# A change to a kernel

A Trainium2 kernel in Tile. Each change is traced through the code before it is run; then its result is given, and at the end why.

## The inputs

From the reference program:

~~~python
D_MODEL = 1024
BATCH = 1
SEQ = 512
DEPTH = 2
N_EVEN = (DEPTH + 1) // 2
N_ODD = DEPTH // 2
POOL_WINDOWS = (2, 4, 8, 16)
N_POOL_GROUPS = len(POOL_WINDOWS)
POOL_DIM = D_MODEL // 2
POOL_GROUP = POOL_DIM // N_POOL_GROUPS
HEAD_DIM = 64
N_HEADS = (D_MODEL // 2) // HEAD_DIM
N_KV_HEADS = 2
GQ = N_HEADS // N_KV_HEADS
Q_DIM = N_HEADS * HEAD_DIM
KV_DIM = N_KV_HEADS * HEAD_DIM
WINDOW = 128
BLOCK = 128
ROPE_THETA = 10000.0
MIX_IN_DIM = POOL_DIM + Q_DIM + 2 * KV_DIM
MIX_OUT_DIM = POOL_DIM + Q_DIM
MAX_POS_OFFSET = 1024
SSM_EXPAND = 2
SSM_D_INNER = SSM_EXPAND * D_MODEL
SSM_HEAD_DIM = 64
SSM_HEADS = SSM_D_INNER // SSM_HEAD_DIM
SSM_GROUPS = 8
SSM_STATE = 128
SSM_CONV = 4
SSM_CHUNK = 128
SSM_CONV_DIM = SSM_D_INNER + 2 * SSM_GROUPS * SSM_STATE
SSM_IN_DIM = SSM_D_INNER + SSM_CONV_DIM + SSM_HEADS
D_FF = 2816
FFN_CONV = 3
NORM_EPS = 1e-6
SSM_NORM_EPS = 1e-5
kernel_name = "hybrid_pool_swa_ssd_convffn"
~~~

The reference program's inputs, by name, type and shape:

~~~text
x: float32 [1, 512, 1024]
positions: int32 [1, 512]
norm_mix: float32 [2, 1024]
norm_ffn: float32 [2, 1024]
norm_final: float32 [1024]
mix_w_in: float32 [1, 1024, 1280]
pool_w: float32 [1, 4, 128, 128]
pool_scale: float32 [1, 512]
attn_sinks: float32 [1, 8]
mix_w_out: float32 [1, 1024, 1024]
ssm_w_in: float32 [1, 1024, 6176]
ssm_conv_w: float32 [1, 4, 4096]
ssm_conv_b: float32 [1, 4096]
ssm_dt_bias: float32 [1, 32]
ssm_A_log: float32 [1, 32]
ssm_D: float32 [1, 32]
ssm_norm: float32 [1, 2048]
ssm_w_out: float32 [1, 2048, 1024]
ffn_w_up: float32 [2, 1024, 5632]
ffn_conv_w: float32 [2, 3, 5632]
ffn_conv_b: float32 [2, 5632]
ffn_w_down: float32 [2, 2816, 1024]
~~~

## The kernel

This version passes the check below. Parts that the changes do not touch are left out, as marked.

~~~python
import math
from contextlib import ExitStack
import numpy as np
import concourse.bacc as bacc
import concourse.bass as bass
import concourse.tile as tile
from concourse import mybir
from concourse._compat import with_exitstack
from concourse.bass_utils import run_bass_kernel_spmd
F32 = mybir.dt.float32
F32R = mybir.dt.float32r
I32 = mybir.dt.int32
# ... lines 13 to 17 left out
P = 128
T = 512
NB = T // P
D = 1024
KD = D // P
# ... lines 23 to 26 left out
GROUPS = 8
POOL_WINDOWS = (2, 4, 8, 16)
EPS = 1e-6
SSM_EPS = 1e-5
C_NMIX = 0
C_NFFN = 16
C_NFIN = 32
C_PSC = 40
C_FW = 44
C_FB = C_FW + 2 * 3 * 44
C_SW = C_FB + 2 * 44
C_SB = C_SW + 4 * 32
C_SNW = C_SB + 32
C_SD = C_SNW + 16
NPAR = C_SD + 16
K_ID = 0
K_TRI = 128
K_ONE = 256
K_MASK = 384
K_INVF = 640
K_CNT = 641
# ... lines 48 to 54 stand in the diff
PI_C2 = 0.0019350051879882812
PI_C3 = 3.0199159795074593e-07
PI_LIM = 3.1415925
@with_exitstack
def trunk_kernel(ctx: ExitStack, tc: tile.TileContext, io):
    nc = tc.nc
    V, A, G, PE = nc.vector, nc.scalar, nc.gpsimd, nc.tensor
    cp = ctx.enter_context(tc.tile_pool(name="cp", bufs=1))
    wp = ctx.enter_context(tc.tile_pool(name="wp", bufs=2))
    sp = ctx.enter_context(tc.tile_pool(name="sp", bufs=2))
    tp = ctx.enter_context(tc.tile_pool(name="tp", bufs=2))
    pp = ctx.enter_context(tc.tile_pool(name="pp", bufs=2, space=PSUM))
    dp = ctx.enter_context(tc.tile_pool(name="dp", bufs=1, space=DRAM))
    uid = [0]
    def nm(s):
        uid[0] += 1
        return f"{s}{uid[0]}"
    def at(tag="A", dt=F32R):
        return sp.tile([P, T], dt, tag="A", name=nm("a"), bufs=16)
    def ct(dt=F32):
        return sp.tile([P, T], dt, tag="C", name=nm("c"), bufs=16)
    def bt(dt=F32R):
        return sp.tile([P, 4, T], dt, tag="B", name=nm("b"), bufs=4)
    def t2(tag, bufs, dt=F32):
        return tp.tile([P, T], dt, tag=tag, name=nm(tag), bufs=bufs)
    def mm():
        return pp.tile([P, T], F32, tag="mm", name=nm("mm"), bufs=4)
    def aux():
        return pp.tile([P, T], F32, tag="aux", name=nm("ax"), bufs=2)
    def yps2():
        return pp.tile([P, 2, T], F32, tag="yp", name=nm("yp"), bufs=1)
    x = cp.tile([P, KD, T], F32, name="x")
    par = cp.tile([P, NPAR], F32, name="par")
    con = cp.tile([P, NCON], F32, name="con")
    row = cp.tile([P, 72], F32, name="row")
    nc.sync.dma_start(par[:, :C_NFFN], io["par"][:, :C_NFFN])
    nc.sync.dma_start(x[:, 0, :], io["xT"][:, 0, :])
    idle = t2("sq", 2)
    V.memset(idle[:], 1.0)
    first = tp.tile([P, 1], F32, tag="first", name="first", bufs=1)
    V.memset(first[:], 1.0)
    A.activation(first[:], first[:], AF.Copy)
    ips = aux()
    for _ in range(WARMUP):
        PE.matmul(ips[:], lhsT=idle[:, P : 2 * P], rhs=idle[:], start=True, stop=True)
    ident = con[:, K_ID : K_ID + P]
    tri = con[:, K_TRI : K_TRI + P]
    swap = con[:, K_ROT : K_ROT + P]
    ones = con[:, K_ONE : K_ONE + P]
    def pc(c):
        return par[:, c : c + 1]
    def load_split(src, kt=8, cols=P):
        w = wp.tile([P, 8, P], F32, tag="w", name=nm("w"), bufs=3)
        h = wp.tile([P, 8, P], F32R, tag="wh", name=nm("wh"), bufs=3)
        l = wp.tile([P, 8, P], F32R, tag="wl", name=nm("wl"), bufs=3)
        nc.sync.dma_start(w[:, :kt, :cols], src)
        A.activation(h[:, :kt, :cols], w[:, :kt, :cols], AF.Copy)
        V.tensor_tensor(out=l[:, :kt, :cols], in0=w[:, :kt, :cols],
                        in1=h[:, :kt, :cols].bitcast(F32), op=ALU.subtract)
        return h, l
    def gemm(ps, ws, kt, rh, rl, first=True, last=True, ts=slice(0, T)):
        h, l = ws
        for k in range(kt):
# ... lines 118 to 123 stand in the diff
                               op0=ALU.mult, op1=ALU.subtract)
    class Stat:
        def __init__(self, count, width=T, lanes=(G,), late=0):
            self.n, self.w, self.lanes, self.late = 0, width, lanes, count - late
            self.parts = []
        def add(self, src):
            w = self.w
            lane = self.n % len(self.lanes)
            self.n += 1
            if len(self.parts) <= lane or self.n > self.late:
                sq = t2("X" if self.n > self.late + 1 else "sacc", 2)
                A.activation(sq[:, :w], src, AF.Square)
                self.parts.append(sq)
            else:
# ... lines 138 to 145 stand in the diff
                    PE.matmul(ps[:, c : c + 1], lhsT=part[:, c * P : (c + 1) * P], rhs=ones[:, 0:1],
                              start=i == 0, stop=i == len(self.parts) - 1)
            sm = tp.tile([P, 4, NB], F32, tag="rt", name=nm("rt"), bufs=2)
            v, s, r, q = (sm[:, i, :nb] for i in range(4))
            V.tensor_scalar(v, ps[:, 0:nb], 1.0 / dim, eps, op0=ALU.mult, op1=ALU.add)
            A.activation(s, v, AF.Sqrt)
            V.reciprocal(r, s)
# ... lines 153 to 167 stand in the diff
        def split(self, k):
            h, l = at(), at()
            split_scaled(x[:, k, :], pc(self.wcol0 + k), h[:], l[:])
            self.hs.append(h[:])
            self.ls.append(l[:])
        def square(self, k):
            self.stat.add(x[:, k, :])
        def tile(self, k):
            self.split(k)
            self.square(k)
    def add_residual(n, ps, rb=None):
        if rb is not None:
            t = t2("p", 3)
            V.tensor_tensor(out=t[:], in0=ps[:], in1=rb[:], op=ALU.mult)
            V.tensor_tensor(out=x[:, n, :], in0=x[:, n, :], in1=t[:], op=ALU.add)
        else:
            V.tensor_tensor(out=x[:, n, :], in0=ps[:], in1=x[:, n, :], op=ALU.add)
    def scaled(ps, rb, out):
        V.tensor_tensor(out=out, in0=ps, in1=rb[:], op=ALU.mult)
    def conv(src, dst, taps, b):
        A.activation(dst, src, AF.Identity, scale=pc(taps[-1]), bias=pc(b))
        for s in range(1, len(taps)):
            V.scalar_tensor_tensor(out=dst[:, s:], in0=src[:, : T - s], scalar=pc(taps[-1 - s]),
                                   in1=dst[:, s:], op0=ALU.mult, op1=ALU.add)
    def finish_out(down, nj, kh, kl):
        H = T // 2
        warm = tp.tile([P, 1], F32, tag="warm", name="warm", bufs=1)
        A.activation(warm[:], ones[:, 0:1], AF.Sqrt)
        ws = []
        for n in range(KD):
            w = wp.tile([P, 8, P], F32, tag="w", name=nm("w"), bufs=3)
            nc.sync.dma_start(w[:, :nj, :], down[n])
            hl = []
            for q in range(2):
                h, l = ((ct(F32R) if n >= KD // 2 else at()).rearrange("p (k m) -> p k m", k=4) for _ in range(2))
                wq = w[:, 4 * q : 4 * q + 4, :]
                A.activation(h, wq, AF.Copy)
                V.tensor_tensor(out=l, in0=wq, in1=h.bitcast(F32), op=ALU.subtract)
                hl.append((h, l))
            ws.append(hl)
        def run(ts):
            w = ts.stop - ts.start
            stat = Stat(KD, w, late=1)
            for n in range(KD):
                ps = mm()
                for q in range(2):
                    gemm(ps[:, :w], ws[n][q], 4, kh[4 * q :], kl[4 * q :], first=q == 0, last=q == 1, ts=ts)
                V.tensor_tensor(out=x[:, n, ts], in0=ps[:, :w], in1=x[:, n, ts], op=ALU.add)
                stat.add(x[:, n, ts])
            return stat
        body, rest = slice(0, H), slice(H, T)
        rb, _ = run(body).finish(D, EPS)
        stat = run(rest)
        for k in range(KD):
            V.scalar_tensor_tensor(out=x[:, k, body], in0=x[:, k, body], scalar=pc(C_NFIN + k),
                                   in1=rb[:, :H], op0=ALU.mult, op1=ALU.mult)
            nc.sync.dma_start(io["out"][k * P : (k + 1) * P, body], x[:, k, body])
        os = [tp.tile([P, 4, H], F32, tag="X", name=nm("o"), bufs=2) for _ in range(2)]
        for k in range(KD):
            A.activation(os[k // 4][:, k % 4, :], x[:, k, rest], AF.Copy, scale=pc(C_NFIN + k))
        pb, _ = stat.finish(D, EPS, copy=False)
        out = io["out"].rearrange("(k p) t -> p k t", p=P)
        for k in range(0, KD, 2):
            o = os[k // 4][:, k % 4 : k % 4 + 2, :]
            V.tensor_tensor(out=o, in0=o, in1=pb[:, :H].unsqueeze(1).to_broadcast([P, 2, H]), op=ALU.mult)
            nc.sync.dma_start(out[:, k : k + 2, rest], o)
    def ffn(layer, cur, nxt):
        rb, _ = cur.stat.finish(D, EPS)
        up, down = io["wup"], io["wdn"]
        for part, (j0, nj) in enumerate(FF_PARTS):
            kh, kl = [], []
            if part % 2 == 0 and layer == 0 or part % 2 == 1 and layer == 1:
                for j in range(nj):
                    kh.append(ct(F32R)[:])
                    kl.append(ct(F32R)[:])
            else:
                for q in range((nj + 3) // 4):
                    h4, l4 = bt(), bt()
                    for i in range(min(4, nj - 4 * q)):
                        kh.append(h4[:, i, :])
                        kl.append(l4[:, i, :])
            for jj in range(nj):
                j = j0 + jj
                cc = []
                for half in range(2):
                    f = half * NF + j
                    ws = load_split(up[layer, f])
                    ps = mm()
                    gemm(ps[:], ws, KD, cur.hs, cur.ls)
                    p = t2("p", 3)
                    scaled(ps[:], rb, p[:])
                    c = t2("acc", 3)
                    w0 = C_FW + layer * 132 + f
                    conv(p[:], c[:], (w0, w0 + 44, w0 + 88), C_FB + layer * 44 + f)
                    cc.append(c)
                u, g = cc
                A.activation(g[:], g[:], AF.Silu)
                V.tensor_tensor(out=u[:], in0=u[:], in1=g[:], op=ALU.mult)
                A.activation(kh[jj], u[:], AF.Copy)
                V.tensor_tensor(out=kl[jj], in0=u[:], in1=kh[jj].bitcast(F32), op=ALU.subtract)
            if part == len(FF_PARTS) - 1 and nxt is None:
                finish_out(down[layer, :, :, j0 : j0 + nj, :], nj, kh, kl)
                return
            for n in range(KD):
                ws = load_split(down[layer, n, :, j0 : j0 + nj, :], nj)
                ps = mm()
                gemm(ps[:], ws, nj, kh, kl)
# ... lines 275 to 281 stand in the diff
        phase, shift, sign = (con[:, K_PH + i : K_PH + i + 1] for i in range(3))
        V.tensor_copy(ang[:], pos[:])
        V.tensor_scalar(ang[:], ang[:], con[:, K_INVF : K_INVF + 1], 0.0, op0=ALU.mult, op1=ALU.add)
        V.tensor_scalar(n[:], ang[:], INV2PI, phase, op0=ALU.mult, op1=ALU.add)
        V.tensor_scalar(n[:], n[:], MAGIC, MAGIC, op0=ALU.add, op1=ALU.subtract)
        V.scalar_tensor_tensor(out=r[:], in0=n[:], scalar=-PI_C1, in1=ang[:], op0=ALU.mult, op1=ALU.add)
        V.scalar_tensor_tensor(out=r[:], in0=n[:], scalar=-PI_C2, in1=r[:], op0=ALU.mult, op1=ALU.add)
        V.scalar_tensor_tensor(out=r[:], in0=n[:], scalar=-PI_C3, in1=r[:], op0=ALU.mult, op1=ALU.add)
# ... lines 290 to 295 stand in the diff
            t = t2("L", 3)
            for head in range(2):
                nc.sync.dma_start(t[64 * head : 64 * head + 64, :], r[64 * half : 64 * half + 64, :])
            res.append(t)
        return res
# ... lines 301 to 331 stand in the diff
                G.tensor_copy(dst[:, :sh], src[:, :sh])
                G.tensor_tensor(out=dst[:, sh:], in0=src[:, sh:], in1=src[:, : T - sh], op=ALU.add)
# ... lines 334 to 381 stand in the diff
            V.tensor_tensor(out=es, in0=row[:, 64:72], in1=m, op=ALU.subtract)
            A.activation(es, es, AF.Exp)
            for i in range(8):
                si = sms[i][:, k0:]
                A.activation(si, si, AF.Exp, bias=neg[:, i : i + 1], accum_out=l[:, i : i + 1])
            V.tensor_tensor(out=l, in0=l, in1=es, op=ALU.add)
            V.reciprocal(r, l)
# ... lines 389 to 435 stand in the diff
        nc.sync.dma_start(wd[:], io["wdt"])
        wn = par[:, C_NMIX + 8 : C_NMIX + 16].unsqueeze(2).to_broadcast([P, KD, NH])
        V.tensor_tensor(out=wd[:], in0=wd[:], in1=wn, op=ALU.mult)
        dfm = mm()
        for k in range(KD):
            q = slice(k % 4 * NH, k % 4 * NH + NH)
            PE.matmul(dfm[q, :], lhsT=wd[:, k, :], rhs=x[:, k, :], start=k < 4, stop=k >= 4)
        dfs = t2("p", 3)
        A.activation(dfs[:], dfm[:], AF.Copy)
        dps = aux()
        for c in range(NB):
            PE.transpose(dps[:, c * P : (c + 1) * P], dfs[:, c * P : (c + 1) * P], ident)
        sd = cp.tile([P, 7, P], F32, name="sd")
        dt, av, acs, dec, dbc, e1, e2 = (sd[:, i, :] for i in range(7))
        def v3(a):
            return a.rearrange("p (c h) -> p c h", h=NH)
        V.reduce_sum(v3(dt), dps.rearrange("p (c q h) -> p c h q", c=NB, q=4), axis=AX.X)
        V.tensor_tensor(out=v3(dt), in0=v3(dt), in1=rt.unsqueeze(2).to_broadcast([P, NB, NH]), op=ALU.mult)
        V.tensor_tensor(out=v3(dt), in0=v3(dt), in1=row[:, 0:NH].unsqueeze(1).to_broadcast([P, NB, NH]),
                        op=ALU.add)
        A.activation(e1, dt, AF.Abs)
        A.activation(e1, e1, AF.Exp, scale=-1.0)
        V.tensor_scalar(e2, e1, 2.0, 0.0, op0=ALU.add, op1=ALU.add)
        V.reciprocal(e2, e2)
        V.tensor_tensor(out=e1, in0=e1, in1=e2, op=ALU.mult)
        V.tensor_tensor(out=e2, in0=e1, in1=e1, op=ALU.mult)
        V.tensor_scalar(av, e2, 1.0 / 17.0, 0.0, op0=ALU.mult, op1=ALU.add)
        for d in (15.0, 13.0, 11.0, 9.0, 7.0, 5.0, 3.0):
            V.scalar_tensor_tensor(out=av, in0=av, scalar=1.0 / d, in1=e2, op0=ALU.add, op1=ALU.mult)
        V.scalar_tensor_tensor(out=av, in0=av, scalar=1.0, in1=e1, op0=ALU.add, op1=ALU.mult)
        V.tensor_scalar(e1, dt, 0.0, 0.0, op0=ALU.max, op1=ALU.add)
        V.scalar_tensor_tensor(out=dt, in0=av, scalar=2.0, in1=e1, op0=ALU.mult, op1=ALU.add)
        ea = tp.tile([P, NH], F32, tag="ea", name="ea", bufs=1)
        A.activation(ea[:], row[:, NH : 2 * NH], AF.Exp)
        V.scalar_tensor_tensor(out=v3(av), in0=v3(dt), scalar=-1.0,
                               in1=ea[:].unsqueeze(1).to_broadcast([P, NB, NH]), op0=ALU.mult, op1=ALU.mult)
        ps = aux()
        PE.matmul(ps[:, 0:P], lhsT=tri, rhs=av, start=True, stop=True)
        PE.matmul(ps[:, P : 2 * P], lhsT=ones, rhs=av, start=True, stop=True)
        PE.matmul(ps[:, 2 * P : 3 * P], lhsT=av, rhs=tri, start=True, stop=True)
        V.tensor_copy(acs, ps[:, 0:P])
        V.tensor_tensor(out=dec, in0=ps[:, P : 2 * P], in1=acs, op=ALU.subtract)
        A.activation(dec, dec, AF.Exp)
        A.activation(dbc, ps[:, P : 2 * P], AF.Exp)
# ... lines 480 to 482 left out
        stat = Stat(16)
        y4 = [bt(F32) for _ in range(4)]
        yv = [y4[i // 4][:, i % 4, :] for i in range(16)]
        def project(t):
            ws = load_split(io["wsi"][t])
            ps = mm()
            gemm(ps[:], ws, KD, cur.hs, cur.ls)
            return ps
        def project_conv(t, dst):
            ps = project(t)
            p = t2("p", 3)
            scaled(ps[:], rb, p[:])
            c = t - 16
            conv(p[:], dst, tuple(C_SW + 32 * i + c for i in range(4)), C_SB + c)
            A.activation(dst, dst, AF.Silu)
        for g in range(GROUPS):
            zs, xs = [], []
            for i in range(2):
                ps = project(2 * g + i)
                z = ct()
                scaled(ps[:], rb, z[:])
                A.activation(z[:], z[:], AF.Silu)
# ... lines 505 to 512 left out
            pb = aux()
# ... lines 514 to 517 left out
            X = tp.tile([P, NB, 4, 64], F32, tag="X", name=nm("X"), bufs=2)
            XD = tp.tile([P, 3, 4, 64], F32, tag="XD", name=nm("XD"), bufs=1)
            dt4, dec4 = (v3(a)[:, :, 4 * g : 4 * g + 4].unsqueeze(3) for a in (dt, dec))
            for t in range(2):
# ... lines 522 to 524 left out
                hs = slice(2 * t, 2 * t + 2)
                V.tensor_tensor(out=X[:, :, hs, :], in0=px.rearrange("p (c h d) -> p c h d", c=NB, h=2),
                                in1=dt4[:, :, hs, :].to_broadcast([P, NB, 2, 64]), op=ALU.mult)
            G.tensor_tensor(out=XD[:], in0=X[:, 0:3], in1=dec4[:, 0:3].to_broadcast([P, 3, 4, 64]),
                            op=ALU.mult)
            pcb = aux()
            for c in range(NB):
                cs = slice(c * P, (c + 1) * P)
                PE.matmul(pcb[:, cs], lhsT=Bt[:, cs], rhs=Ct[:, cs], start=True, stop=True)
            cb = ct()
            V.tensor_tensor(out=cb.rearrange("p (c l) -> p c l", c=NB),
                            in0=pcb.rearrange("p (c l) -> p c l", c=NB),
                            in1=tri.unsqueeze(1).to_broadcast([P, NB, P]), op=ALU.mult)
            Y2 = yps2()
            Y = [Y2[:, t, :] for t in range(2)]
            prev = None
            for c in range(NB):
                cs = slice(c * P, (c + 1) * P)
                h0 = c * NH + 4 * g
                R = tp.tile([P, 4, P], F32, tag="R", name=nm("R"), bufs=3)
                nc.sync.dma_start(R[:], scr[h0 : h0 + 4, :].partition_broadcast(P))
                L = tp.tile([P, 4, P], F32, tag="L", name=nm("L"), bufs=3)
                for r in range(4):
                    V.tensor_scalar(L[:, r, :], R[:, r, :], acs[:, h0 + r : h0 + r + 1], 0.0,
                                    op0=ALU.subtract, op1=ALU.min)
                A.activation(L[:], L[:], AF.Exp)
                V.tensor_tensor(out=L[:], in0=L[:], in1=cb[:, cs].unsqueeze(1).to_broadcast([P, 4, P]),
                                op=ALU.mult)
                if c:
                    A.activation(R[:], R[:], AF.Exp)
                    G.tensor_tensor(out=R[:], in0=R[:], in1=Ct[:, cs].unsqueeze(1).to_broadcast([P, 4, P]),
                                    op=ALU.mult)
                yr = [Y2[(r % 2) * 64 : (r % 2) * 64 + 64, r // 2, cs] for r in range(4)]
                for r in range(4):
                    PE.matmul(yr[r], lhsT=X[:, c, r, :], rhs=L[:, r, :], start=True, stop=c == 0)
                if c:
                    for r in range(4):
                        PE.matmul(yr[r], lhsT=prev[:, r, :], rhs=R[:, r, :], start=False, stop=True)
                if c < NB - 1:
                    pst = aux()[:, :256].rearrange("p (r d) -> p r d", r=4)
                    PE.matmul(pst, lhsT=Bk[:, cs], rhs=XD[:, c], start=True, stop=True)
                    new = tp.tile([P, 4, 64], F32, tag="S", name=nm("S"), bufs=3)
                    if c == 0:
                        V.tensor_copy(new[:], pst)
                    else:
                        for r in range(4):
                            V.scalar_tensor_tensor(out=new[:, r, :], in0=prev[:, r, :],
                                                   scalar=dbc[:, h0 + r : h0 + r + 1], in1=pst[:, r, :],
                                                   op0=ALU.mult, op1=ALU.add)
                    prev = new
            for t in range(2):
                f = 2 * g + t
                V.scalar_tensor_tensor(out=yv[f], in0=xs[t][:], scalar=pc(C_SD + f), in1=Y[t],
                                       op0=ALU.mult, op1=ALU.add)
                V.tensor_tensor(out=yv[f], in0=yv[f], in1=zs[t][:], op=ALU.mult)
                stat.add(yv[f])
        kh, kl = [], []
        for f in range(16):
            h, l = (at(), at()) if f < 8 else (ct(F32R), ct(F32R))
            split_scaled(yv[f], pc(C_SNW + f), h[:], l[:])
            kh.append(h[:])
            kl.append(l[:])
        rb2 = None
        for n in range(KD):
            ps = mm()
            for half in range(2):
                ws = load_split(io["wso"][n, :, 8 * half : 8 * half + 8, :])
                gemm(ps[:], ws, 8, kh[8 * half :], kl[8 * half :], first=half == 0, last=half == 1)
            if rb2 is None:
                rb2, _ = stat.finish(2 * D, SSM_EPS)
# ... lines 595 to 631 stand in the diff
def _constants():
    c = np.zeros((P, NCON), np.float32)
    i = np.arange(P)
    c[:, K_ID : K_ID + P] = np.eye(P)
    c[:, K_TRI : K_TRI + P] = i[:, None] <= i[None, :]
    c[:, K_ROT : K_ROT + P] = np.eye(P)[i ^ 32]
    c[:, K_PH] = np.where(i < 64, 0.25, 0.0)
    c[:, K_PH + 1] = np.where(i < 64, 0.5 * math.pi, 0.0)
    c[:, K_PH + 2] = np.where((i >= 64) & (i % 64 < 32), -1.0, 1.0)
    c[:, K_ONE : K_ONE + P] = 1.0
    rel = i[:, None] + P - np.arange(2 * P)[None, :]
    c[:, K_MASK : K_MASK + 256] = np.where((rel >= 0) & (rel < P), 0.0, -1e30)
    inv = (10000.0 ** (-np.arange(0, 64, 2) / 64.0)).astype(np.float32)
    c[:, K_INVF] = inv[i % 32]
    t = np.arange(16)
    for g, w in enumerate(POOL_WINDOWS):
        c[:, K_CNT + 16 * g : K_CNT + 16 * (g + 1)] = w / np.minimum(t + 1, w)
    return c
def _tiled(w):
    k, n = w.shape
    return np.ascontiguousarray(w.reshape(k // P, P, n // P, P).transpose(2, 1, 0, 3))
def _cols(v):
    return v.reshape(-1, P).T
def _layout(i):
    i = {k: np.asarray(v) for k, v in i.items()}
    a = {}
    a["xT"] = np.ascontiguousarray(i["x"][0].T.reshape(KD, P, T).transpose(1, 0, 2))
    a["pos"] = np.ascontiguousarray(i["positions"].reshape(1, T))
# ... lines 660 to 662 left out
    a["wmi"] = _tiled(i["mix_w_in"][0][:, cols])
    wmo = _tiled(i["mix_w_out"][0][np.concatenate([np.arange(512), 512 + qcols])])
    a["wmo"] = np.ascontiguousarray(wmo.reshape(4, 2, P, 2, 4, P).transpose(3, 0, 2, 1, 4, 5).reshape(2, 4, P, 8, P))
    a["poolw"] = np.ascontiguousarray(i["pool_w"][0].transpose(1, 0, 2))
    wsi = i["ssm_w_in"][0]
    a["wsi"] = _tiled(wsi[:, : 6144])
    a["wdt"] = np.ascontiguousarray(wsi[:, 6144:].reshape(KD, P, NH).transpose(1, 0, 2))
# ... lines 670 to 672 left out
    par = [_cols(i["norm_mix"]), _cols(i["norm_ffn"]), _cols(i["norm_final"]), _cols(i["pool_scale"]),
           _cols(i["ffn_conv_w"]), _cols(i["ffn_conv_b"]), _cols(i["ssm_conv_w"]), _cols(i["ssm_conv_b"]),
           _cols(i["ssm_norm"]), _cols(np.repeat(i["ssm_D"].reshape(-1), 64))]
    a["par"] = np.ascontiguousarray(np.concatenate(par, axis=1))
    a["row"] = np.concatenate([i["ssm_dt_bias"].reshape(-1), i["ssm_A_log"].reshape(-1),
                               i["attn_sinks"].reshape(-1)]).reshape(1, 72)
    a["con"] = _constants()
    return a
def kernel(**inputs):
    arrays = _layout(inputs)
    nc = bacc.Bacc("TRN2", target_bir_lowering=False, num_devices=1)
    io = {k: nc.dram_tensor(k, v.shape, mybir.dt.from_np(v.dtype), kind="ExternalInput").ap()
          for k, v in arrays.items()}
    io["out"] = nc.dram_tensor("out", (D, T), F32, kind="ExternalOutput").ap()
    with tile.TileContext(nc, schedule_with_timeline_sim=True) as tc:
        trunk_kernel(tc, io)
    r = run_bass_kernel_spmd(nc, [arrays], core_ids=[0])
    return np.ascontiguousarray(r.results[0]["out"].T)[None]
~~~

## The check

Each version is built for the chip and then run in the instruction-level simulator with its race detector on. The run must end, and the outputs must be finite and agree with the reference within bounds. A version can fail by a data race, a semaphore race, a deadlock, NaN or inf, wrong values, a read of memory that it has not written, or a refusal by the build. The simulator fills memory that was never written with NaN and refuses most reads of bytes that still belong to an earlier tile. Tile gives a tile its slot at its first write; tiles of one tag take their slots in the order in which the code first writes them, while other ready work may be reordered; a deadlock over slots is found when the kernel is built.

## Change 1, to the kernel above

~~~diff
--- before.py
+++ after.py
@@ -48,7 +48,12 @@
 K_PH = K_CNT + 64
 K_ROT = K_PH + 3
 NCON = K_ROT + P
+PE_ENGINE = mybir.EngineType.PE
 WARMUP = 3
+HURRY = 3000
+SCORES_AT = ((56, 62), (66, 70), (75, 79), (88, 92))
+ATTEND_AT = ((84,), (95, 98), (102, 105), (108, 111))
+POOL_AT = (89, 85, 81, 76)
 INV2PI = 1.0 / (2.0 * math.pi)
 MAGIC = 12582912.0
 PI_C1 = 6.28125
@@ -118,6 +123,39 @@
             PE.matmul(ps, lhsT=h[:, k, :], rhs=rh[k][:, ts], start=first and k == 0, stop=False)
             PE.matmul(ps, lhsT=h[:, k, :], rhs=rl[k][:, ts], start=False, stop=False)
             PE.matmul(ps, lhsT=l[:, k, :], rhs=rh[k][:, ts], start=False, stop=last and k == kt - 1)
+    class Line:
+        def __init__(self, start=0):
+            self.n, self.steps, self.sides = start, [], []
+        def product(self, ws, kt, hs, ls, done, part=lambda w: w):
+            got = {}
+            def step(k):
+                if k == 0:
+                    got["ps"], got["ws"] = mm(), [part(w) for w in ws()]
+                gemm(got["ps"][:], [w[:, k : k + 1, :] for w in got["ws"]], 1, hs[k:], ls[k:],
+                     first=k == 0, last=k == kt - 1)
+                if k == kt - 1:
+                    done(got["ps"])
+            self.steps += [(lambda k=k: step(k)) for k in range(kt)]
+        def at(self, pos, fn):
+            self.sides.append((pos, len(self.sides), fn))
+        def run(self):
+            todo = sorted(self.sides, key=lambda s: s[:2])
+            for i, step in enumerate(self.steps):
+                while todo and todo[0][0] <= self.n + i:
+                    todo.pop(0)[2]()
+                step()
+            for _, _, fn in todo:
+                fn()
+    def ahead(loads):
+        ready = []
+        def more():
+            if loads:
+                ready.append(loads.pop(0)())
+        more()
+        def take():
+            more()
+            return ready.pop(0)
+        return take
     def split_scaled(src, wcol, h, l):
         A.activation(h, src, AF.Copy, scale=wcol)
         V.scalar_tensor_tensor(out=l, in0=src, scalar=wcol, in1=h.bitcast(F32),
@@ -138,8 +176,8 @@
                 sq, acc = t2("sq", 2), self.parts[lane]
                 A.activation(sq[:, :w], src, AF.Square)
                 self.lanes[lane].tensor_tensor(out=acc[:, :w], in0=acc[:, :w], in1=sq[:, :w], op=ALU.add)
-        def finish(self, dim, eps, copy=True):
-            w, nb = self.w, self.w // P
+        def sums(self, dim, eps):
+            nb = self.w // P
             ps = aux()
             for c in range(nb):
                 for i, part in enumerate(self.parts):
@@ -153,15 +191,21 @@
             V.scalar_tensor_tensor(out=q, in0=r, scalar=-0.5, in1=r, op0=ALU.mult, op1=ALU.mult)
             V.tensor_tensor(out=q, in0=q, in1=v, op=ALU.mult)
             V.scalar_tensor_tensor(out=r, in0=q, scalar=1.5, in1=r, op0=ALU.add, op1=ALU.mult)
+            return r
+        def spread(self, r, copy=True):
+            w, nb = self.w, self.w // P
             pb = aux()
             for c in range(nb):
                 PE.matmul(pb[:, c * P : (c + 1) * P], lhsT=r[:, c : c + 1].to_broadcast([P, P]), rhs=ident,
                           start=True, stop=True)
             if not copy:
-                return pb, r
+                return pb
             rb = t2("rb", 1)
             A.activation(rb[:, :w], pb[:, :w], AF.Copy)
-            return rb, r
+            return rb
+        def finish(self, dim, eps, copy=True):
+            r = self.sums(dim, eps)
+            return self.spread(r, copy), r
     class Next:
         def __init__(self, wcol0, lanes=(G,)):
             self.wcol0, self.stat, self.hs, self.ls = wcol0, Stat(KD, lanes=lanes), [], []
@@ -275,7 +319,7 @@
                 add_residual(n, ps)
                 if part == len(FF_PARTS) - 1:
                     nxt.tile(n)
-    def rope_tables(rb):
+    def rope_angles():
         pos = t2("p", 3, I32)
         nc.sync.dma_start(pos[:], io["pos"].partition_broadcast(P))
         ang, n, r = t2("acc", 3), t2("p", 3), t2("L", 3)
@@ -290,6 +334,8 @@
         V.tensor_scalar(r[:], r[:], shift, PI_LIM, op0=ALU.add, op1=ALU.min)
         V.tensor_scalar(r[:], r[:], -PI_LIM, 0.0, op0=ALU.max, op1=ALU.add)
         A.activation(r[:], r[:], AF.Sin, scale=sign)
+        return r
+    def rope_tables(r, rb):
         V.tensor_tensor(out=r[:], in0=r[:], in1=rb[:], op=ALU.mult)
         res = []
         for half in range(2):
@@ -301,31 +347,51 @@
     def mixer(cur, nxt, first_ps):
         poolw = tp.tile([P, 4, P], F32, tag="R", name="poolw", bufs=3)
         nc.sync.dma_start(poolw[:], io["poolw"])
-        rb, rt = cur.stat.finish(D, EPS)
         hp, lp, ha, la = bt(), bt(), bt(), bt()
-        def project(t):
-            if t < len(first_ps):
-                return first_ps[t]
-            ps = mm()
-            gemm(ps[:], load_split(io["wmi"][t]), KD, cur.hs, cur.ls)
-            return ps
-        def unrotated(t):
-            ps = project(t)
+        line = Line(2 * KD)
+        take = ahead([lambda t=t: load_split(io["wmi"][t]) for t in (2, 3, 4, 5, 9, 8, 7, 6)]
+                     + [lambda h=h, n=n: load_split(io["wmo"][h, n]) for h in range(2) for n in range(4)])
+        scale, tables, ub, po = {}, [], {}, {}
+        def unrotated(ps):
             f, s = ct(), ct()
             A.activation(f[:], ps[:], AF.Copy)
             for b in range(4):
                 G.dma_start(s[32 * b : 32 * b + 32, :], f[32 * (b ^ 1) : 32 * (b ^ 1) + 32, :])
             return f, s
         def rotate(f, s):
+            cos, sin = tables
             G.tensor_tensor(out=f[:], in0=f[:], in1=cos[:], op=ALU.mult)
             V.tensor_tensor(out=s[:], in0=s[:], in1=sin[:], op=ALU.mult)
             V.tensor_tensor(out=f[:], in0=f[:], in1=s[:], op=ALU.add)
-            return f
-        def pool(g, w):
-            ps = project(6 + g)
-            ub = ct()
-            scaled(ps[:], rb, ub[:])
-            src = ub
+        raw = [unrotated(first_ps[0])]
+        vf = t2("p", 3)
+        vt = tp.tile([P, 3, 4, 64], F32, tag="XD", name="vt", bufs=1).rearrange("p a b c -> p (a b c)")
+        A.activation(vf[:], first_ps[1][:], AF.Copy)
+        angles = rope_angles()
+        def sums():
+            scale["rt"] = cur.stat.sums(D, EPS)
+        def spread():
+            scale["rb"] = cur.stat.spread(scale["rt"])
+            tables.extend(rope_tables(angles, scale["rb"]))
+            rotate(*raw[0])
+        def values():
+            pv = aux()
+            for c in range(NB):
+                PE.transpose(pv[:, c * P : (c + 1) * P], vf[:, c * P : (c + 1) * P], ident)
+            for c in range(NB):
+                A.activation(vt[:, c * P : (c + 1) * P], pv[:, c * P : (c + 1) * P], AF.Copy,
+                             scale=scale["rt"][:, c : c + 1])
+        def query(ps):
+            raw.append(unrotated(ps))
+            if tables:
+                rotate(*raw[-1])
+            else:
+                late.append(raw[-1])
+        late = []
+        def pooled(g, ps):
+            ub[g] = t2("R", 3) if g >= 2 else t2("L", 3) if g else ct()
+            scaled(ps[:], scale["rb"], ub[g][:])
+            src = ub[g]
             for m in range(g + 1):
                 sh = 1 << m
                 dst = t2("acc", 3)
@@ -334,48 +400,38 @@
                 src = dst
             V.tensor_tensor(out=src[:, :16], in0=src[:, :16],
                             in1=con[:, K_CNT + 16 * g : K_CNT + 16 * (g + 1)], op=ALU.mult)
-            V.scalar_tensor_tensor(out=ub[:], in0=src[:], scalar=1.0 / w, in1=ub[:],
+            V.scalar_tensor_tensor(out=ub[g][:], in0=src[:], scalar=1.0 / POOL_WINDOWS[g], in1=ub[g][:],
                                    op0=ALU.mult, op1=ALU.subtract)
-            po = aux()
-            PE.matmul(po[:], lhsT=poolw[:, g, :], rhs=ub[:], start=True, stop=True)
-            split_scaled(po[:], pc(C_PSC + g), hp[:, g, :], lp[:, g, :])
-        raw = [unrotated(0)]
-        ps = project(1)
-        vf, vt = t2("p", 3), ct()
-        A.activation(vf[:], ps[:], AF.Copy)
-        raw += [unrotated(t) for t in range(2, 6)]
-        cos, sin = rope_tables(rb)
-        k, *q = [rotate(*r) for r in raw]
-        for g in range(2):
-            pool(g, POOL_WINDOWS[g])
-        pv = aux()
-        for c in range(NB):
-            PE.transpose(pv[:, c * P : (c + 1) * P], vf[:, c * P : (c + 1) * P], ident)
-        for c in range(NB):
-            A.activation(vt[:, c * P : (c + 1) * P], pv[:, c * P : (c + 1) * P], AF.Copy, scale=rt[:, c : c + 1])
+        def pool_map(g):
+            ps = aux()
+            PE.matmul(ps[:], lhsT=poolw[:, g, :], rhs=ub[g][:], start=True, stop=True)
+            split_scaled(ps[:], pc(C_PSC + g), hp[:, g, :], lp[:, g, :])
         mask = con[:, K_MASK : K_MASK + 256]
-        def scores(n):
+        blocks = []
+        def scores(n, jj):
+            if jj == 0:
+                blocks.append(({}, tp.tile([P, 5, 8], F32, tag="st", name=nm("st"), bufs=3)))
+            sms, st = blocks[n]
             k0 = 0 if n else P
             keys = slice(n * P + k0 - P, (n + 1) * P)
-            sms = {}
-            st = tp.tile([P, 5, 8], F32, tag="st", name=nm("st"), bufs=3)
-            for jj in range(2):
-                ss = [mm().rearrange("p (j k) -> p j k", j=2) for _ in range(2)]
+            ss = yps2().rearrange("p s (j k) -> p s j k", j=2)
+            for j in range(2):
+                for p in range(2):
+                    rows = slice(64 * p, 64 * p + 64)
+                    PE.matmul(ss[:, p, j, k0:], lhsT=raw[1 + 2 * jj + j][0][rows, n * P : (n + 1) * P],
+                              rhs=raw[0][0][rows, keys], start=True, stop=True)
+            for p in range(2):
+                sm = (t2("p", 3) if n == 2 and jj else ct()).rearrange("p (j k) -> p j k", j=2)
                 for j in range(2):
-                    for p in range(2):
-                        rows = slice(64 * p, 64 * p + 64)
-                        PE.matmul(ss[p][:, j, k0:], lhsT=q[2 * jj + j][rows, n * P : (n + 1) * P],
-                                  rhs=k[rows, keys], start=True, stop=True)
-                for p in range(2):
-                    sm = ct().rearrange("p (j k) -> p j k", j=2)
-                    for j in range(2):
-                        i = 4 * p + 2 * jj + j
-                        V.tensor_tensor_reduce(out=sm[:, j, k0:], in0=ss[p][:, j, k0:], in1=mask[:, k0:],
-                                               scale=0.125, scalar=row[:, 64 + i : 65 + i], op0=ALU.add,
-                                               op1=ALU.max, accum_out=st[:, 0, i : i + 1])
-                        sms[i] = sm[:, j, :]
-            return sms, st
-        def soften(n, sms, st):
+                    i = 4 * p + 2 * jj + j
+                    V.tensor_tensor_reduce(out=sm[:, j, k0:], in0=ss[:, p, j, k0:], in1=mask[:, k0:],
+                                           scale=0.125, scalar=row[:, 64 + i : 65 + i], op0=ALU.add,
+                                           op1=ALU.max, accum_out=st[:, 0, i : i + 1])
+                    sms[i] = sm[:, j, :]
+            if jj:
+                soften(n)
+        def soften(n):
+            sms, st = blocks[n]
             k0 = 0 if n else P
             m, neg, l, es, r = (st[:, i, :] for i in range(5))
             V.tensor_scalar(neg, m, -1.0, 0.0, op0=ALU.mult, op1=ALU.add)
@@ -389,47 +445,73 @@
             for i in range(8):
                 si = sms[i][:, k0:]
                 G.tensor_scalar(si, si, r[:, i : i + 1], 0.0, op0=ALU.mult, op1=ALU.add)
-        def attend(n, sms):
-            k0 = 0 if n else P
+        def turn(n, i):
+            c0 = (0 if n else P) + i * P
+            pt = yps2()
+            for h in range(8):
+                PE.transpose(pt[:, h // 4, (h % 4) * P : (h % 4 + 1) * P], blocks[n][0][h][:, c0 : c0 + P], ident)
+            pT = tp.tile([P, 2, T], F32, tag="X", name=nm("pT"), bufs=2)
+            with tc.high_priority(offset=HURRY):
+                A.activation(pT[:], pt[:], AF.Copy)
+            po[n, i] = pT
+        def weigh(n, i):
             kbs = ([n - 1] if n else []) + [n]
-            o = aux()
-            for i, kb in enumerate(kbs):
-                c0 = k0 + i * P
-                pt = yps2()
-                for h in range(8):
-                    PE.transpose(pt[:, h // 4, (h % 4) * P : (h % 4 + 1) * P], sms[h][:, c0 : c0 + P], ident)
-                pT = tp.tile([P, 2, T], F32, tag="X", name=nm("pT"), bufs=2)
-                A.activation(pT[:], pt[:], AF.Copy)
-                for p in range(2):
-                    PE.matmul(o[p * 64 : p * 64 + 64, :], lhsT=vt[:, kb * P + p * 64 : kb * P + p * 64 + 64],
-                              rhs=pT[:, p, :], start=i == 0, stop=i == len(kbs) - 1)
+            if i == 0:
+                po[n] = aux()
+            o, kb = po[n], kbs[i]
+            for p in range(2):
+                PE.matmul(o[p * 64 : p * 64 + 64, :], lhsT=vt[:, kb * P + p * 64 : kb * P + p * 64 + 64],
+                          rhs=po[n, i][:, p, :], start=i == 0, stop=i == len(kbs) - 1)
+            if i < len(kbs) - 1:
+                return
             o4 = o.rearrange("p (j t) -> p j t", j=4)
             hh, ll = ha[:, :, n * P : (n + 1) * P], la[:, :, n * P : (n + 1) * P]
-            A.activation(hh, o4, AF.Copy)
-            V.tensor_tensor(out=ll, in0=o4, in1=hh.bitcast(F32), op=ALU.subtract)
-        def out_half(half, n2, h, l):
-            ws = load_split(io["wmo"][half, n2])
-            for i in range(2):
-                ps = mm()
-                gemm(ps[:], [w[:, 4 * i : 4 * i + 4, :] for w in ws], 4,
-                     [h[:, j, :] for j in range(4)], [l[:, j, :] for j in range(4)])
-                add_residual(2 * n2 + i, ps)
-                if half:
-                    nxt.tile(2 * n2 + i)
-        blocks = [scores(0)]
-        for n in range(NB):
-            if n + 1 < NB:
-                blocks.append(scores(n + 1))
-            soften(n, *blocks[n])
-            if n:
-                attend(n - 1, blocks[n - 1][0])
-        attend(NB - 1, blocks[NB - 1][0])
-        for g in range(2, 4):
-            pool(g, POOL_WINDOWS[g])
-        for n2 in range(4):
-            out_half(0, n2, hp, lp)
-        for n2 in range(4):
-            out_half(1, n2, ha, la)
+            with tc.high_priority(offset=HURRY):
+                A.activation(hh, o4, AF.Copy)
+                V.tensor_tensor(out=ll, in0=o4, in1=hh.bitcast(F32), op=ALU.subtract)
+        for j in range(4):
+            line.product(take, KD, cur.hs, cur.ls, query)
+        for g in range(3, -1, -1):
+            line.product(take, KD, cur.hs, cur.ls, lambda ps, g=g: pooled(g, ps))
+        pair, first = {}, {}
+        def out_ws(half, n):
+            if n % 2 == 0:
+                pair[half] = take()
+            return [w[:, n % 2 * 4 : n % 2 * 4 + 4, :] for w in pair[half]]
+        def first_step(j, n):
+            if j == 3:
+                first[n] = mm(), out_ws(0, n)
+            ps, ws = first[n]
+            gemm(ps[:], [w[:, j : j + 1, :] for w in ws], 1, [hp[:, j, :]], [lp[:, j, :]], first=j == 3, last=j == 0)
+            if j == 0:
+                add_residual(n, ps)
+        line.steps += [(lambda j=j, n=n: first_step(j, n)) for j in range(3, -1, -1) for n in range(4)]
+        for n in range(4, KD):
+            line.product(lambda n=n: out_ws(0, n), 4, [hp[:, j, :] for j in range(4)],
+                         [lp[:, j, :] for j in range(4)], lambda ps, n=n: add_residual(n, ps))
+        def last(n, ps):
+            add_residual(n, ps)
+            nxt.tile(n)
+        for n in range(KD):
+            line.product(lambda n=n: out_ws(1, n), 4, [ha[:, j, :] for j in range(4)],
+                         [la[:, j, :] for j in range(4)], lambda ps, n=n: last(n, ps))
+        def rotate_late():
+            for r in late:
+                rotate(*r)
+        line.at(22, sums)
+        line.at(34, values)
+        line.at(36, spread)
+        line.at(36, rotate_late)
+        for n, places in enumerate(SCORES_AT):
+            for jj, pos in enumerate(places):
+                line.at(pos, lambda n=n, jj=jj: scores(n, jj))
+        for g, pos in enumerate(POOL_AT):
+            line.at(pos, lambda g=g: pool_map(g))
+        for n, places in enumerate(ATTEND_AT):
+            for i, pos in enumerate(places):
+                line.at(pos, lambda n=n, i=i: turn(n, i))
+                line.at(pos + 3, lambda n=n, i=i: weigh(n, i))
+        line.run()
     def ssm(cur, nxt):
         rb, rt = cur.stat.finish(D, EPS)
         wd = wp.tile([P, KD, NH], F32, tag="w", name="wd", bufs=3)
@@ -595,37 +677,38 @@
             add_residual(n, ps, rb2)
             nxt.tile(n)
     st = [Next(C_NMIX), Next(C_NFFN), Next(C_NMIX + 8), Next(C_NFFN + 8)]
-    raw, halves, first_ps = [], [], [mm(), mm()]
-    for t in range(2):
-        raw.append(wp.tile([P, 8, P], F32, tag="w", name=nm("w"), bufs=3))
-        halves.append([wp.tile([P, 8, P], F32R, tag=tag, name=nm(tag), bufs=3) for tag in ("wh", "wl")])
-    for k in range(KD):
-        if k:
-            nc.sync.dma_start(x[:, k, :], io["xT"][:, k, :])
-        if k in (0, 1, 3, 4):
-            i = (0, 1, 3, 4).index(k)
-            t, ks = i % 2, slice(4 * (i // 2), 4 * (i // 2) + 4)
-            nc.sync.dma_start(raw[t][:, ks, :], io["wmi"][t][:, ks, :])
-    for k in range(KD):
-        if k % 4 == 0:
-            ks = slice(k, k + 4)
+    with tc.manual_schedule(engines={PE_ENGINE}):
+        raw, halves, first_ps = [], [], [mm(), mm()]
+        for t in range(2):
+            raw.append(wp.tile([P, 8, P], F32, tag="w", name=nm("w"), bufs=3))
+            halves.append([wp.tile([P, 8, P], F32R, tag=tag, name=nm(tag), bufs=3) for tag in ("wh", "wl")])
+        for k in range(KD):
+            if k:
+                nc.sync.dma_start(x[:, k, :], io["xT"][:, k, :])
+            if k in (0, 1, 3, 4):
+                i = (0, 1, 3, 4).index(k)
+                t, ks = i % 2, slice(4 * (i // 2), 4 * (i // 2) + 4)
+                nc.sync.dma_start(raw[t][:, ks, :], io["wmi"][t][:, ks, :])
+        for k in range(KD):
+            if k % 4 == 0:
+                ks = slice(k, k + 4)
+                for t in range(2):
+                    (h, l), w = halves[t], raw[t]
+                    if t:
+                        A.activation(h[:, ks, :], w[:, ks, :], AF.Copy)
+                    else:
+                        V.tensor_copy(h[:, ks, :], w[:, ks, :])
+                    V.tensor_tensor(out=l[:, ks, :], in0=w[:, ks, :], in1=h[:, ks, :].bitcast(F32), op=ALU.subtract)
+            st[0].split(k)
             for t in range(2):
-                (h, l), w = halves[t], raw[t]
-                if t:
-                    A.activation(h[:, ks, :], w[:, ks, :], AF.Copy)
-                else:
-                    V.tensor_copy(h[:, ks, :], w[:, ks, :])
-                V.tensor_tensor(out=l[:, ks, :], in0=w[:, ks, :], in1=h[:, ks, :].bitcast(F32), op=ALU.subtract)
-        st[0].split(k)
-        for t in range(2):
-            gemm(first_ps[t][:], [w[:, k : k + 1, :] for w in halves[t]], 1, st[0].hs[k:], st[0].ls[k:],
-                 first=k == 0, last=k == KD - 1)
-    for k in range(KD):
-        st[0].square(k)
-    nc.sync.dma_start(con[:], io["con"])
-    nc.sync.dma_start(par[:, C_NFFN:], io["par"][:, C_NFFN:])
-    nc.sync.dma_start(row[:], io["row"].partition_broadcast(P))
-    mixer(st[0], st[1], first_ps)
+                gemm(first_ps[t][:], [w[:, k : k + 1, :] for w in halves[t]], 1, st[0].hs[k:], st[0].ls[k:],
+                     first=k == 0, last=k == KD - 1)
+        for k in range(KD):
+            st[0].square(k)
+        nc.sync.dma_start(con[:], io["con"])
+        nc.sync.dma_start(par[:, C_NFFN:], io["par"][:, C_NFFN:])
+        nc.sync.dma_start(row[:], io["row"].partition_broadcast(P))
+        mixer(st[0], st[1], first_ps)
     ffn(0, st[1], st[2])
     ssm(st[2], st[3])
     ffn(1, st[3], None)
~~~

### Trace

1. Hunks in order.
- Constants: `PE_ENGINE`, `HURRY`, `SCORES_AT`, `ATTEND_AT`, `POOL_AT`.
- `Line` (a list of PE steps with side jobs placed by position) and `ahead` (weights one load early; tags w, wh, wl, 3 slots each).
- `Stat.finish` splits into `sums` and `spread` (aux, rt, rb).
- `rope_tables` splits into `rope_angles` and `rope_tables` (tags p, acc, L).
- Mixer head: `vt` moves to tag XD, `ub` to R, L and C.
- `scores` uses `yps2()` (2 banks, 1 slot) and C or p; `attend` splits into `turn` (yp, X) and `weigh` (aux, `ha`, `la`).
- Output steps: mm, `pair`, residual; then the side placements.
- Tail: the first projections and the mixer go under `manual_schedule` for PE.

2. Positions. `line = Line(2 * KD)` starts at 16. Four queries of 8 steps take 16–47. Pools g=3,2,1,0 take 48–55, 56–63, 64–71, 72–79. `first_step` takes 16 steps: j=3 at 80–83, j=2 at 84–87, j=1 at 88–91, j=0 at 92–95. First-half products for n=4..7, four steps each, take 96–111. Second-half products for n=0..7 take 112–143. `run` calls a side when `todo[0][0] <= self.n + i`, just before that step.

3. Are weights taken in the right order? Loads are tiles 2,3,4,5 for queries, 9,8,7,6 for pools 3..0, then `wmo` (0,0..3) and (1,0..3). Step 80 takes (0,0) and loads (0,1); step 82 takes (0,1) and loads (0,2): three slots live. Step 96 takes (0,2) and loads (0,3), needing one slot; (0,0) was last read at 93. The early part holds two `halves` and one load ahead, also three. This closes.

4. PSUM slots: mm 4, aux 2, yp 2 banks make 8. The four `first` tiles open at 80–83 while every earlier mm tile has its reader already emitted; step 96 follows `add_residual(0)` at 92. `po[n] = aux()` for n=1 is held from 98 to 101, for n=2 from 105 to 108; pool maps end at 89. For yp, each user emits its evacuation in the same call, before the next user. No slot cycle appears.

5. Could C run out? Five f,s pairs make 10 slots; rotation frees the five s. Scores 0 and 1 add eight to the five f, giving 13; `scores(2, 0)` gives 15; `scores(2, 1)` takes two of p; `ub[0]`, first written after step 79, gives 16. `scores(3, 0)` at 88 needs two more, and `turn(0, 0)` at 84 has transposed all eight heads of block 0, freeing four. This closes exactly at 16.

6. Other tags. R holds `poolw`, `ub[3]`, `ub[2]`: three. L holds angles, cos, sin: three; `ub[1]` comes after step 71, past the last rotation at 47. p holds `vf`, `pos`, `n`; all are finished before 79. st has 3 slots, and block 3 opens at 88, after the last use of block 0's statistics in `soften(0)`. XD has 768 fp32 columns against the 512 used by `vt`; X is 4 KiB both before and now.

7. Are names written before reads? `sums` at 22 sets `scale["rt"]`, read at 34 and 36. At 36 `spread` fills `tables`, then `rotate_late` rotates queries 0 and 1, which finished at 23 and 31. Queries 2 and 3 finish at 39 and 47 and rotate at once. `scores(0, 0)` at 56 finds all five rotated. `late` is bound before `line.run()`.

8. Is `hp` in time? `pool_map(3)` at 76 precedes step 80, `(2)` at 81 precedes 84, `(1)` at 85 precedes 88, `(0)` at 89 precedes 92. `ub[0]` is written after step 79. Steps 96–111 read all four slices after 89. In time.

9. Are the scores' row tiles in separate banks? Rows 0–63 write `ss[:, 0, ...]`, rows 64–127 write `ss[:, 1, ...]`; each p covers 512 fp32, one 2 KiB bank. The Trainium skill's page on PSUM says that two row tiles may not share one bank at the same time, and here they do not.

10. Is `ha` in time? `weigh` runs at `pos + 3`. Block 0: 87. Block 1: 98 and 101. Block 2: 105 and 108. Block 3 has places (108, 111), so `weigh(3, 0)` runs at 111 and `weigh(3, 1)` at 114. Only the last call of a block passes `if i < len(kbs) - 1: return` and writes `hh, ll = ha[:, :, n * P : (n + 1) * P], ...`; for n=3 that is columns 384–511 of every j, written at 114.

11. Who reads first? Step 112 is the second half's n=0, k=0: `gemm(..., 1, hs[k:], ls[k:])` with `hs[0] = ha[:, 0, :]` and default `ts=slice(0, T)`, so its moving operand is columns 0–511 of `ha` and `la`, j=0. Step 113 reads j=1 likewise. Both are emitted before the side at 114. Step 114 calls `weigh(3, 1)` first, so j=2 and j=3 are good.

12. Could scheduling rescue the read? `high_priority` on the split speeds ACT and VectorE work, but Tile's dependencies follow the traced order: the write of columns 384–511 comes after the reads of steps 112 and 113 and must wait for them. The matmuls of `weigh(3, 1)` also follow those steps on PE, whose order is held to the code's. The early read is fixed on every schedule.

13. Do those bytes hold anything? `ha` and `la` are two of the four B slots, first used by this mixer; their tiles receive their slots at block 0's split. No earlier bt tile held these two slots, and the only writers are the `weigh` calls. Columns 384–511 of j=0 and j=1 have therefore never been written and hold the NaN fill. The product enters `ps` for n=0, then `x[:, 0, 384:512]`, then the later norms.

14. Weighing. Slots, banks, names and `hp` close. One certain fault remains: two out-projection steps read `ha`/`la` columns 384–511 two positions before their writer. It is met first as a read of never-written SBUF, with NaN as the consequence should the run go on. The forecast is a failure by that read, NaN being the next likeliest label.

Verdict before the run: it reads memory that it has not written, or goes out of bounds (chance of passing: 4 in 100).

### Result

The version read memory that it had not written, or went out of bounds.

~~~text
RuntimeError: Attempt to read data for sbuf tensor b37_226 (id: 45) accessed memory that's partially uninitialized
~~~

## Trying a fix

Step 11 found this. Counting the `nm` calls makes `b37` the `ha` tile: `hp` is 35, `lp` 36, `ha` 37. The partial gap is its unwritten columns 384–511. The last `weigh` must run by 112; moving only block 3's places supplies that.

~~~diff
--- before.py
+++ after.py
@@ -53,5 +53,5 @@
 HURRY = 3000
 SCORES_AT = ((56, 62), (66, 70), (75, 79), (88, 92))
-ATTEND_AT = ((84,), (95, 98), (102, 105), (108, 111))
+ATTEND_AT = ((84,), (95, 98), (102, 105), (106, 109))
 POOL_AT = (89, 85, 81, 76)
 INV2PI = 1.0 / (2.0 * math.pi)
~~~

`weigh(3, 0)` now runs at 109 and `weigh(3, 1)` at 112, before step 112, since sides precede their step. The risk is slots: `turn(3, 0)` at 106 needs the X slot last read by `weigh(2, 0)` at 105, and `turn(3, 1)` at 109 the one read at 108. The aux tile of block 2 also ends at 108. Block 3's scores are softened at 92. A pass is likely; a deadlock over slots from the new places is the main doubt. Chance of passing: 88 in 100.

The patched version passed the check.

The pass confirms that this pair of places keeps every read of `ha` behind its writes and builds without a deadlock; it was not run on a chip. The patch cures the fault. It gives up the wider spacing of block 3's turns: `turn(3, 0)` now follows `turn(2, 1)` by one position, not three. The offset `pos + 3` was another place: `pos + 1` would also put the last call at 112. That was not run.

## Why change 1 failed

The rule comes from the code and the message: the writer must be emitted before the reader. When the writer comes after it in the code, as here, Tile's dependencies only make the late write wait for the read. The original kernel called `attend(NB - 1, ...)` before any `out_half(1, ...)`, which protected these lines.

A run on the chip would suffer too: the products would take whatever those SBUF bytes held (not run).

The trace in hindsight. The forecast before the run was right. Steps 10 and 11 decided it, and both hold. Step 14's "two positions before their writer" fits step 112 only; step 113 is one position before. Step 12 leans on a guess where it says PE "order is held to the code's", since what `manual_schedule` does is not printed; the finding stands without it, because the late write depends on the earlier read. The first result settles step 14's doubt: the simulator refused the read before any NaN could spread. That the first version reached the simulator confirms the slot closures of steps 3 to 6 for its own places, since a deadlock over slots is found when the kernel is built. The trace named no second fault, and none showed.

To carry over. When side jobs are placed by position among numbered steps, compute, for each step, the position of the last job that writes any of the bytes the step reads, counting any offset such as `pos + 3`. In this `Line`, where the step needs what that job writes, that position must be no later than the step's own, because a side placed at a step's position runs before the step.
